# A change to a kernel

A Trainium2 kernel in raw Bass. Each change is traced through the code before it is run; then its result is given, and at the end why.

## The inputs

From the reference program:

~~~python
D_MODEL = 1024
BATCH = 1
SEQ = 128
DEPTH = 2
DEC_BATCH = 1
DEC_SEQ = 512
PAST_LEN = 128
GRID_W = 64
ROPE_BASE = 10000.0
NORM_EPS = 1e-6
Q_BLOCK = 128
F_GROUPS = 4
F_CH = 64
D_FOURIER = F_GROUPS * F_CH
DIFF_HEADS = 4
DIFF_DH = 64
D_DIFF = DIFF_HEADS * 2 * DIFF_DH
MLA_HEADS = 4
MLA_Q_RANK = 256
MLA_KV_RANK = 128
MLA_NOPE = 64
MLA_ROPE = 32
MLA_V = 64
D_MLA = MLA_HEADS * MLA_V
D_MIX = D_FOURIER + D_DIFF + D_MLA
IN_SPLITS = (D_FOURIER, D_DIFF, D_DIFF, D_DIFF, MLA_Q_RANK, MLA_KV_RANK, MLA_ROPE)
IN_COLS = sum(IN_SPLITS)
IN_OFFSETS = tuple(int(o) for o in np.cumsum(IN_SPLITS)[:-1])
N_EXPERTS = 16
EC_CAPACITY_FACTOR = 2
EXPERT_FF = 1024
N_MOD = 6
kernel_name = 'hybrid_fourier_diffattn_mla_ec_dit_step'
_drawn_inputs = setup_inputs
def setup_inputs(seed: int = 0) -> dict:
    key = jax.random.key(seed)
    ks = jax.random.split(key, 26)
    f32 = jnp.float32
    nrm = lambda k, shape, s=1.0: (jax.random.normal(k, shape, f32) * s)
    return {
        'x_prompt': nrm(ks[0], (BATCH, SEQ, D_MODEL)),
        'x_sample': nrm(ks[1], (DEC_BATCH, DEC_SEQ, D_MODEL)),
        'cache_diff_k': nrm(ks[2], (DEC_BATCH, DEPTH, PAST_LEN, DIFF_HEADS, 2 * DIFF_DH)),
        'cache_diff_v': nrm(ks[3], (DEC_BATCH, DEPTH, PAST_LEN, DIFF_HEADS, 2 * DIFF_DH)),
        'cache_mla_ckv': nrm(ks[4], (DEC_BATCH, DEPTH, PAST_LEN, MLA_KV_RANK)),
        'cache_mla_kpe': nrm(ks[5], (DEC_BATCH, DEPTH, PAST_LEN, MLA_ROPE)),
        'c': nrm(ks[6], (DEC_BATCH, D_MODEL)),
        'c_ctx': nrm(ks[7], (D_MODEL,)),
        'w_ada': nrm(ks[8], (DEPTH, D_MODEL, N_MOD * D_MODEL), 0.5 * D_MODEL ** -0.5),
        'b_ada': nrm(ks[9], (DEPTH, N_MOD * D_MODEL), 0.02),
        'g_attn': 1.0 + nrm(ks[10], (DEPTH, D_MODEL), 0.1),
        'g_ffn': 1.0 + nrm(ks[11], (DEPTH, D_MODEL), 0.1),
        'w_in': nrm(ks[12], (DEPTH, D_MODEL, IN_COLS), D_MODEL ** -0.5),
        'w_four': nrm(ks[13], (DEPTH, F_GROUPS, F_CH, F_CH), F_CH ** -0.5),
        'diff_lambda': nrm(ks[14], (DEPTH, 4, DIFF_DH), 0.1),
        'g_subln': 1.0 + nrm(ks[15], (DEPTH, 2 * DIFF_DH), 0.1),
        'g_mla_q': 1.0 + nrm(ks[16], (DEPTH, MLA_Q_RANK), 0.1),
        'w_mla_uq': nrm(ks[17], (DEPTH, MLA_Q_RANK, MLA_HEADS * (MLA_NOPE + MLA_ROPE)), MLA_Q_RANK ** -0.5),
        'g_mla_kv': 1.0 + nrm(ks[18], (DEPTH, MLA_KV_RANK), 0.1),
        'w_mla_ukv': nrm(ks[19], (DEPTH, MLA_KV_RANK, MLA_HEADS * (MLA_NOPE + MLA_V)), MLA_KV_RANK ** -0.5),
        'w_out': nrm(ks[20], (DEPTH, D_MIX, D_MODEL), D_MIX ** -0.5),
        'w_router': nrm(ks[21], (DEPTH, D_MODEL, N_EXPERTS), D_MODEL ** -0.5),
        'w_e_gate': nrm(ks[22], (DEPTH, N_EXPERTS, D_MODEL, EXPERT_FF), D_MODEL ** -0.5),
        'w_e_up': nrm(ks[23], (DEPTH, N_EXPERTS, D_MODEL, EXPERT_FF), D_MODEL ** -0.5),
        'w_e_down': nrm(ks[24], (DEPTH, N_EXPERTS, EXPERT_FF, D_MODEL), EXPERT_FF ** -0.5),
        'g_final': 1.0 + nrm(ks[25], (D_MODEL,), 0.1),
    }
def setup_inputs(seed=0):
    import zlib
    import numpy as np
    out = dict(_drawn_inputs(seed))
    spreads = {}
    factors = {'cache_mla_ckv': 7.161, 'cache_mla_kpe': 8.0, 'g_subln': 2.681, 'g_mla_q': 8.0}
    for name, (base, spread) in spreads.items():
        noise = np.random.default_rng([zlib.crc32(name.encode()), seed]).standard_normal(out[name].shape)
        drawn = base * np.exp(spread * noise) if base else spread * noise
        out[name] = jnp.asarray(drawn.astype(out[name].dtype))
    for name, factor in factors.items():
        out[name] = (out[name] * factor).astype(out[name].dtype)
    return out
~~~

## The kernel

This version passes the check below. Parts that the changes do not touch are left out, as marked.

~~~python
from contextlib import ExitStack
import numpy as np
import concourse.bass as bass
from concourse import mybir
F32 = mybir.dt.float32
F32R = mybir.dt.float32r
ALU = mybir.AluOpType
ACT = mybir.ActivationFunctionType
AX = mybir.AxisListType
P = 128
D = 1024
KD = D // P
DEPTH = 2
CTX, LAT, PAST = 128, 512, 128
TOK = CTX + LAT
NB = TOK // P
KEYS = LAT + PAST
GRID_W = 64
ROPE_BASE = 10000.0
EPS = 1e-6
HEADS = 4
DH = 64
NOPE, ROPE, VDIM = 64, 32, 64
QM = NOPE + ROPE
F_CH = 64
E_N = 16
PAIRS = E_N // 2
CAP = 2 * LAT // E_N
CAPX = 2 * CTX // E_N
SLOT_TOK = CAP + CAPX
N_MOD = 6
# ... lines 32 to 42 left out
K_ID, K_ROTD, K_ROTM = 0, 128, 256
K_ROPED = K_ROTM + QM
K_ROPEM = K_ROPED + 2 * LAT
# ... lines 46 to 54 left out
GROUPS_OF_PAIR = [(0, GATE, 0), (0, UP, 0), (0, GATE, 1), (0, UP, 1), (1, GATE, 0), (1, UP, 0), (1, GATE, 1), (1, UP, 1),
                  (0, DOWN, 0), (0, DOWN, 1), (1, DOWN, 0), (1, DOWN, 1)]
PIECES = 4
YE_AT = 5664
SPLIT_AT = 10144
ARENA = SPLIT_AT + 4 * KD * 2 * SLOT_TOK
XROW = 32
# ... lines 62 to 68 left out
    def __init__(self, sem, per, setup=0, step=1):
        self.sem, self.per, self.setup, self.step = sem, per, setup, step
    def at(self, turn, k):
        return turn * (self.per * self.step) + (self.setup + k) * self.step
def build(nc, a):
    ctx = ExitStack()
    with ctx:
        def sb(name, shape):
            return ctx.enter_context(nc.sbuf_tensor(name, shape, F32))
        def signal(name, per, setup=0, step=1):
            return Signal(ctx.enter_context(nc.semaphore(name)), per, setup, step)
        def reused(first, *later):
            for name, shape, dt in (first, *later):
                with nc.sbuf_tensor(name, shape, dt) as t:
                    yield t
        xT = sb("xT", [P, KD, TOK])
        consts = sb("consts", [P, K_W])
        ones = sb("ones", [P, P])
        scr = sb("scr", [P, 2, TOK])
        rstd, back = reused(("rstd", [P, TOK], F32), ("back", [P, LAT], F32R))
        ctx.enter_context(nc.sbuf_tensor("rstd_place", [P, TOK], F32))
        rope_a = sb("rope_a", [P, 2, LAT])
        vec_rows = sb("vec_rows", [N_VEC, P])
        vecT = sb("vecT", [P, N_VEC])
        mod = sb("mod", [P, N_MOD * KD, 2])
# ... lines 94 to 108 left out
        chanw = sb("chanw", [P, 2, 2, P])
        k_rows = sb("k_rows", [P, HEADS * P])
# ... lines 111 to 120 left out
        gates = sb("gates", [SLOT_TOK, 2])
        ring, ring_lo = reused(("ring", [P, RING, KD, 512], F32), ("ring_lo", [P, RING, KD, 512], F32R))
        ctx.enter_context(nc.sbuf_tensor("ring_place", [P, RING, KD, 512], F32))
        hT, w_hi = reused(("hT", [P, KD, TOK], F32), ("w_hi", [P, PIECES, 2, 512], F32R))
        ctx.enter_context(nc.sbuf_tensor("hT_place", [P, KD, TOK], F32))
        with nc.sbuf_tensor("arena", [P, ARENA], F32) as arena:
            pass
        ctx.enter_context(nc.sbuf_tensor("arena_front", [P, YE_AT], F32))
        ye_hi, yex, ye_lo = (ctx.enter_context(nc.sbuf_tensor(n, [P, D], F32R)) for n in ("ye_hi", "yex", "ye_lo"))
        backx = ctx.enter_context(nc.sbuf_tensor("backx", [P, CTX], F32R))
        ctx.enter_context(nc.sbuf_tensor("arena_middle", [P, SPLIT_AT - YE_AT - 3 * D - CTX], F32))
        xs_hi, xs_lo = (ctx.enter_context(nc.sbuf_tensor(n, [P, KD, 2, SLOT_TOK], F32R)) for n in ("xs_hi", "xs_lo"))
        hm_hi, hm_lo = (ctx.enter_context(nc.sbuf_tensor(n, [P, 2, KD, SLOT_TOK], F32R)) for n in ("hm_hi", "hm_lo"))
        def region(at, *dims):
            n = int(np.prod(dims))
            v = arena[:, at:at + n]
            if len(dims) == 2:
                v = v.rearrange("p (a b) -> p a b", a=dims[0])
            if len(dims) == 3:
                v = v.rearrange("p (a b c) -> p a b c", a=dims[0], b=dims[1])
            return v
        qT = region(0, HEADS, TOK)
        kT = region(2560, HEADS, CTX + KEYS)
        v_rows = region(5632, NB, HEADS * P)
        vm_rows = region(5632, NB + 1, HEADS * VDIM)
        ckvT = region(8192, CTX + KEYS)
        kpeT = region(8960, CTX + KEYS)
        y_mla = region(9728, 2, TOK)
        probs = region(11008, 2, 2, TOK)
        cqT = region(11008, 2, TOK)
        chan_rows = region(11008, NB, 2, 2 * P)
        probsT = region(13568, 2, NB, P)
        zfT = region(13568, 2, TOK)
        ckv_rows = region(14848, P)
        kpe_rows = region(14976, ROPE)
        dprod = region(15008, 2, DH)
        yT = hT
# ... lines 158 to 169 stand in the diff
        cond_rows = region(0, P)[0:3 * KD, :]
        cond_e = region(P, P)[0:2 * KD, :]
        x_rows = hT[:, :, :].rearrange("p a b -> p (a b)").rearrange("p (b d) -> p b d", b=NB)
        ident = consts[:, K_ID:K_ID + P]
        rot_diff = consts[:, K_ROTD:K_ROTD + P]
        rot_mla = consts[:, K_ROTM:K_ROTM + QM]
        cos_d, sin_d = consts[:, K_ROPED:K_ROPED + LAT], consts[:, K_ROPED + LAT:K_ROPED + 2 * LAT]
        cos_m, sin_m = consts[:, K_ROPEM:K_ROPEM + LAT], consts[:, K_ROPEM + LAT:K_ROPEM + 2 * LAT]
        iota = consts[:, K_IOTA:K_IOTA + CAP]
        eps = consts[:, K_EPS:K_EPS + 1]
        S = [ctx.enter_context(nc.psum_tensor(f"S{i}", [P, 1024], F32)) for i in range(2)]
        T = ctx.enter_context(nc.psum_tensor("T", [P, 1024], F32))
        U = ctx.enter_context(nc.psum_tensor("U", [P, 1024], F32))
        lat_bank = [T[:, 0:512], T[:, 512:1024]]
        ctx_bank = [U[:, 0:512], U[:, 512:1024]]
        sum_lat, sum_ctx = S[0][:, 0:512], S[0][:, 512:512 + CTX]
        rot_bank = S[1][:, 0:512]
        misc_bank = S[1][:, 512:1024]
# ... lines 188 to 219 left out
        mix_ps, mix_sb = signal("mix_ps", KD), signal("mix_sb", KD)
        outs_done = signal("outs_done", OUTS, 0, 16)
        lg_ps, lg_shift, lg_exp, aff_rows = (signal(n, 1) for n in ("lg_ps", "lg_shift", "lg_exp", "aff_rows"))
        aff_ps, pos_done, pr_ps = (signal(n, 1) for n in ("aff_ps", "pos_done", "pr_ps"))
        pr_sb = signal("pr_sb", 1, 1)
        hr_ps, hr_v, hr_a = signal("hr_ps", NB), signal("hr_v", NB), signal("hr_a", NB)
        pick_done, lg_rows, xg_rows = (signal(n, 1) for n in ("pick_done", "lat_rows_sb", "ctx_rows_sb"))
# ... lines 227 to 233 stand in the diff
        silu_done, hm_done = signal("silu_done", 4), signal("hm_done", 4)
        th_ps, hh_done, hl_done = signal("th_ps", 2), signal("hh_done", 2), signal("hl_done", 2)
        t_clear = signal("t_clear", 1)
        ye0_hi, ye0_lo = signal("ye0_hi", 2), signal("ye0_lo", 2)
        ye1_hi, rows_done = signal("ye1_hi", 2), signal("rows_done", 1)
        add_ps, add_sb = signal("add_ps", KD), signal("add_sb", KD, 1)
# ... lines 240 to 245 left out
        def _(sp):
# ... lines 247 to 253 left out
            with sp.Fori(0, DEPTH) as l:
# ... lines 255 to 267 left out
                def load(i, src, last_read):
# ... lines 269 to 271 left out
                    rows = src.rearrange("(k p) n -> p k n", p=P)
                    n = rows.shape[2]
                    sp.dma_start(ring[:, i % RING, :, 0:n], rows).then_inc(slot_in[i % RING].sem, 16)
# ... lines 275 to 285 left out
                def small_weights():
# ... lines 287 to 294 left out
                    for j in range(4):
                        half = (j % 2) * F_CH
# ... lines 297 to 310 left out
                def expert_piece(pair, j):
                    later, j = divmod(j, PAIR_CHUNKS)
                    i, matrix, half = GROUPS_OF_PAIR[j]
# ... lines 314 to 329 left out
        def _(g):
# ... lines 331 to 334 left out
            g.memset(pos_rows[:, :, E_N:E_N + 2], -1.0).then_inc(fill_done.sem, 1)
# ... lines 336 to 345 left out
        def _(pe):
# ... lines 347 to 349 left out
            pe.sem_inc(gr_ps.sem, RING)
            pe.sem_inc(piece_ps.sem, PIECES - 1)
# ... lines 352 to 359 left out
            pe.transpose(misc_bank[:, 0:3 * KD], cond_rows[:, :], ident[0:3 * KD, 0:3 * KD]).then_inc(cond_ps.sem, 1)
# ... lines 361 to 373 left out
            def wide_norm(l, which):
                for k in range(KD):
# ... lines 376 to 378 left out
                    pe.matmul(sum_ctx, ones[:, :], scr[:, k % 2, 0:CTX], **flags).then_inc(sq_used.sem, 1)
            with pe.Fori(0, DEPTH) as l:
                turn = l * (LAYER_CHUNKS // RING * 16)
                pe.wait_ge(vec_in.sem, vec_in.at(l + 1, 0))
                pe.transpose(misc_bank[:, 0:N_VEC], vec_rows[:, :], ident[0:N_VEC, 0:N_VEC]).then_inc(vec_ps.sem, 1)
# ... lines 384 to 421 left out
                for u, c0, m in ((0, 0, P), (1, P, P), (2, 2 * P, P), (3, C_END - C_CQ - QM, QM)):
                    lat, cx = unit_banks(u)
# ... lines 424 to 436 left out
                pe.transpose(misc_bank[0:QM, P:2 * P], cache_kpe[:, :], ident).then_inc(tr_ps.sem, 1)
# ... lines 438 to 443 left out
                for h in range(HEADS):
                    u = 4 + h
                    lat, cx = unit_banks(u)
# ... lines 447 to 452 left out
                for h in range(HEADS):
                    u = 8 + h
                    lat, _ = unit_banks(u)
# ... lines 456 to 471 left out
                pe.transpose(misc_bank[:, P:P + ROPE], kpeT[NOPE:QM, 0:P], ident[NOPE:QM, NOPE:QM]).then_inc(tr_ps.sem, 1)
# ... lines 473 to 475 left out
                def scores(it):
                    kind, h, b = ITS[it]
                    k0, nk = key_cols(b)
                    for comp, g in enumerate(groups(it)):
                        if g % GROUPS >= 2:
                            pe.wait_ge(exp_done.sem, exp_done.at(l, g - 1))
                        rows = slice(0, QM) if kind == "mla" else slice(comp * DH, (comp + 1) * DH)
# ... lines 483 to 497 left out
                def apply_probs(it):
# ... lines 499 to 504 left out
                    for j, kb in enumerate(blocks):
                        if kind == "mla":
                            half = (h % 2) * VDIM
# ... lines 508 to 526 left out
                for c, u0 in ((CH_Q, 12), (CH_K, 16)):
                    w = slot(turn, c)
                    for h in range(HEADS):
                        u = u0 + h
                        lat, cx = unit_banks(u)
# ... lines 532 to 546 left out
                for j in range(2):
                    lat, cx = unit_banks(20 + j)
# ... lines 549 to 575 left out
                for j in range(2):
                    lat, cx = S[0][:, 0:512], ctx_bank[1][:, 0:CTX]
                    if j == 0:
                        lat, cx = U[:, 0:512], S[0][:, 512:512 + CTX]
                    pe.wait_ge(fa_sb.sem, fa_sb.at(l, NB))
                    for part in range(2):
                        cols = slice(part * P, (part + 1) * P)
# ... lines 583 to 585 left out
                    for part in range(2):
                        cols = slice(part * P, (part + 1) * P)
# ... lines 588 to 601 left out
                for c in range(2):
                    w = slot(turn, CH_OUT + c)
                    for m in range(4):
                        n = 4 * c + m
                        if n >= 2:
                            pe.wait_ge(mix_sb.sem, mix_sb.at(l, n - 1))
# ... lines 608 to 611 left out
                pe.wait_ge(mix_sb.sem, mix_sb.at(l, KD))
# ... lines 613 to 634 left out
                for b in range(NB):
                    mm = pe.transpose(T[:, b * E_N:(b + 1) * E_N], pos[:, b * P:(b + 1) * P], ident[0:E_N, 0:E_N])
                mm.then_inc(pr_ps.sem, 1)
                def gather_lat(u):
                    pe.wait_ge(pick_done.sem, pick_done.at(u, 1))
                    for half in range(2):
                        for b in range(4):
                            mm = pe.matmul(U[:, half * 512:(half + 1) * 512], pick[:, b, :],
                                           h_rows[:, b + 1, half * 512:(half + 1) * 512], start=(b == 0), stop=(b == 3))
                    mm.then_inc(gl_ps.sem, 1)
                def gather_ctx(u):
                    pe.wait_ge(lg_rows.sem, lg_rows.at(u, 1))
                    for half in range(2):
                        mm = pe.matmul(U[0:2 * CAPX, half * 512:(half + 1) * 512], pickx[:, :],
                                       h_rows[:, 0, half * 512:(half + 1) * 512], start=True, stop=True)
                    mm.then_inc(gx_ps.sem, 1)
                def turn_lat(u):
                    pe.wait_ge(xg_rows.sem, xg_rows.at(u, 1))
                    for k in range(KD):
                        mm = pe.transpose(U[:, k * P:(k + 1) * P], slot_rows[:, k * P:(k + 1) * P], ident)
                    mm.then_inc(tl_ps.sem, 1)
# ... lines 656 to 662 stand in the diff
                pe.wait_ge(hr_a.sem, hr_a.at(l, NB))
                gather_lat(u)
# ... lines 665 to 678 stand in the diff
                    def group(g, between={}):
                        i, matrix, half = GROUPS_OF_PAIR[g]
                        if matrix == DOWN:
                            out = T[0:SLOT_TOK, half * 512:(half + 1) * 512]
                        else:
                            out = S[half][0:SLOT_TOK, matrix * 512:(matrix + 1) * 512]
                        for piece in range(PIECES):
                            n = g * PIECES + piece
                            pe.wait_ge(lo_done.sem, lo_done.at(t, n + 1))
                            for kk in range(2):
                                k = 2 * piece + kk
                                x_hi = hm_hi[:, i, k, :] if matrix == DOWN else xs_hi[:, k, i, :]
                                x_lo = hm_lo[:, i, k, :] if matrix == DOWN else xs_lo[:, k, i, :]
                                w_low = ring_lo[:, g % RING, k, :]
                                pe.matmul(out, x_lo, w_hi[:, piece, kk, :], start=(k == 0), stop=False)
                                pe.matmul(out, x_hi, w_hi[:, piece, kk, :], start=False, stop=False)
# ... lines 695 to 701 stand in the diff
                            c0 = (j // 4) * 512 + (j % 4) * SLOT_TOK
# ... lines 703 to 710 stand in the diff
                        for b in range(4):
                            pe.matmul(out[0:CAP, :], pick[:, b, i * CAP:(i + 1) * CAP], cur_gate[:, b + 1, i:i + 1],
                                      start=(b == 0), stop=(b == 3))
# ... lines 714 to 735 stand in the diff
                    turn_ctx(u)
                    group(9)
                    pe.wait_ge(hl_done.sem, hl_done.at(t, 2))
                    pe.wait_ge(ye0_lo.sem, ye0_lo.at(t, 1))
                    group(10)
                    pe.wait_ge(sel_done.sem, sel_done.at(t, 1))
                    pe.matmul(U[:, 0:LAT], sel[:, :, :].rearrange("e i c -> e (i c)"), pos[:, CTX:TOK], start=True, stop=True)
                    pe.matmul(U[:, 512:512 + CTX], selx[:, :, :, :].rearrange("e a i c -> e (a i c)"), pos[:, 0:CTX],
                              start=True, stop=True).then_inc(place_ps.sem, 1)
                    pe.wait_ge(ye0_lo.sem, ye0_lo.at(t, 2))
                    group(11)
# ... lines 747 to 753 stand in the diff
            for b in range(NB):
                if b >= 2:
                    pe.wait_ge(fin_v.sem, b - 1)
                    pe.wait_ge(fin_a.sem, b - 1)
                if b == 0:
                    pe.wait_ge(rms_done.sem, rms_done.at(DEPTH, 1))
                for k in range(KD):
                    mm = pe.transpose(S[b % 2][:, k * P:(k + 1) * P], hT[:, k, b * P:(b + 1) * P], ident)
                mm.then_inc(fin_ps.sem, 1)
        @block.scalar
        def _(act):
# ... lines 765 to 772 left out
            def squares(l, which):
                for k in range(KD):
                    if k >= 2:
                        act.wait_ge(sq_used.sem, sq_used.at(l, which * KD + k - 1))
                    if which == 1:
                        act.wait_ge(mix_sb.sem, mix_sb.at(l, k + 1))
                    act.activation(scr[:, k % 2, :], xT[:, k, :], ACT.Square).then_inc(sq_done.sem, 1)
# ... lines 780 to 788 left out
            with act.Fori(0, DEPTH) as l:
                act.wait_ge(add_sb.sem, add_sb.at(l * (PAIRS + 1), 0))
                squares(l, 0)
                root(D, sq_used.sem, sq_used.at(l, KD), l, 1, rms_done.sem)
                for c in range(ADA_CHUNKS):
# ... lines 794 to 796 left out
                    act.activation(scr[:, c % 2, 0:512], lat_bank[c % 2], ACT.Copy).then_inc(adar_sb.sem, 1)
# ... lines 798 to 801 left out
                def ctx_copy(u, dst):
                    act.wait_ge(unit_ps.sem, unit_ps.at(l, u + 1))
                    m = dst.shape[0]
                    act.activation(dst, ctx_bank[u % 2][0:m, 0:dst.shape[1]], ACT.Copy).then_inc(unit_ctx.sem, 1)
                def narrow_square(n, src, lat_ready):
                    act.wait_ge(*lat_ready)
                    act.activation(scr[:, n % 2, :], src, ACT.Square).then_inc(nsq_done.sem, 1)
# ... lines 809 to 815 left out
                act.activation(kpeT[NOPE:QM, 0:CTX], ctx_bank[1][NOPE:QM, 0:CTX], ACT.Copy).then_inc(unit_ctx.sem, 1)
# ... lines 817 to 821 left out
                act.activation(kpeT[NOPE:QM, TOK:TOK + PAST], misc_bank[NOPE:QM, P:2 * P], ACT.Copy).then_inc(tr_sb.sem, 1)
# ... lines 823 to 834 left out
                act.activation(kpe_rows[:, :], misc_bank[:, P:P + ROPE], ACT.Copy).then_inc(tr_sb.sem, 1)
# ... lines 836 to 862 left out
                for b in range(NB):
                    act.wait_ge(v_ps.sem, v_ps.at(l, b + 1))
                    act.activation(v_rows[:, b, :], S[0][:, (b % 2) * 512:(b % 2 + 1) * 512], ACT.Copy).then_inc(v_sb.sem, 1)
# ... lines 866 to 873 left out
                act.activation(k_rows[:, :], misc_bank, ACT.Copy).then_inc(tr_sb.sem, 1)
                act.wait_ge(tr_sb.sem, tr_sb.at(l, 4))
                act.dma_start(a["new_diff_k"][0, l].rearrange("t h d -> t (h d)"), k_rows[:, :]).then_inc(outs_done.sem, 16)
# ... lines 877 to 895 left out
                root(D, sq_used.sem, sq_used.at(l, 2 * KD), l, 8, rms_done.sem)
# ... lines 897 to 900 left out
                for b in range(NB):
                    act.wait_ge(hr_ps.sem, hr_ps.at(l, b + 1))
                    act.activation(h_rows[:, b, 512:1024], S[b % 2][:, 512:1024], ACT.Copy).then_inc(hr_a.sem, 1)
                def copy_lat_rows(u):
                    act.wait_ge(gl_ps.sem, gl_ps.at(u, 1))
# ... lines 906 to 912 stand in the diff
                       .then_inc(xl_hi.sem, 1)
                def high_ctx(u):
                    act.wait_ge(tx_ps.sem, tx_ps.at(u, 1))
                    act.activation(xs_hi[:, :, :, CAP:SLOT_TOK],
                                   S[0][:, 0:KD * 2 * CAPX].rearrange("p (k i c) -> p k i c", k=KD, i=2), ACT.Copy)\
# ... lines 918 to 923 left out
                def out_rows(i, half, done):
                    cols = slice(half * 512, (half + 1) * 512)
                    act.activation(ye_hi[i * CAP:(i + 1) * CAP, cols], T[0:CAP, cols], ACT.Copy)
                    act.activation(yex[i * XROW:i * XROW + CAPX, cols], T[CAP:SLOT_TOK, cols], ACT.Copy)\
                       .then_inc(done.sem, 1)
                with act.Fori(0, PAIRS) as pair:
                    t = l * PAIRS + pair
                    u = l * (PAIRS + 1) + pair + 1
                    def high_pieces(g):
                        act.wait_ge(slot_in[g % RING].sem,
                                    (l * LAYER_CHUNKS + DENSE_CHUNKS + pair * PAIR_CHUNKS) * (16 // RING) + (g // RING + 1) * 16)
                        for piece in range(PIECES):
                            if piece < PIECES - 1:
                                act.wait_ge(piece_ps.sem, piece_ps.at(t, (g - 1) * (PIECES - 1) + piece + 1))
                            else:
                                act.wait_ge(gr_ps.sem, gr_ps.at(t, g))
                            act.activation(w_hi[:, piece, :, :], ring[:, g % RING, 2 * piece:2 * piece + 2, :], ACT.Copy)\
                               .then_inc(hi_done.sem, 1)
                    def silu(i, half):
                        act.wait_ge(gr_ps.sem, gr_ps.at(t, 4 * i + 2 * half + 1))
                        act.activation(hm_rows[i][0:SLOT_TOK, half * 512:(half + 1) * 512], S[half][0:SLOT_TOK, 0:512], ACT.Silu)\
                           .then_inc(silu_done.sem, 1)
                    def high_middle(i):
                        act.wait_ge(th_ps.sem, th_ps.at(t, i + 1))
                        act.activation(hm_hi[:, i, :, :].rearrange("p (b j) c -> p b (j c)", b=2),
# ... lines 949 to 960 stand in the diff
                    high_pieces(3)
                    silu(0, 1)
                    high_pieces(4)
                    high_pieces(5)
# ... lines 965 to 985 left out
            act.wait_ge(add_sb.sem, add_sb.at(DEPTH * (PAIRS + 1), 0))
            squares(DEPTH, 0)
            root(D, sq_used.sem, sq_used.at(DEPTH, KD), DEPTH, 1, rms_done.sem)
            for b in range(NB):
                act.wait_ge(fin_ps.sem, b + 1)
                act.activation(arena[:, b * D + 512:(b + 1) * D], S[b % 2][:, 512:1024], ACT.Copy).then_inc(fin_a.sem, 1)
        @block.vector
        def _(ve):
            count = [0]
            def link(ins):
                count[0] += 1
                ins.then_inc(step_v, 1)
# ... lines 998 to 1002 left out
            for k in range(KD):
                ve.wait_ge(xt_ps.sem, k + 1)
                ve.tensor_copy(xT[:, k, 0:CTX], ctx_bank[k % 2][:, 0:CTX])
                ve.tensor_copy(xT[:, k, CTX:TOK], lat_bank[k % 2]).then_inc(xt_sb.sem, 1)
            ve.wait_ge(cond_ps.sem, 1)
# ... lines 1008 to 1013 stand in the diff
                for k in range(KD):
                    ve.tensor_tensor(hT[:, k, :], xT[:, k, :], rstd[:, :], ALU.mult).then_inc(xn_done.sem, 1)
            with ve.Fori(0, DEPTH) as l:
                ve.sem_clear(step_v)
# ... lines 1018 to 1022 left out
                for c in range(ADA_CHUNKS):
                    ve.wait_ge(ada_ps.sem, ada_ps.at(l, c + 1))
                    ve.tensor_tensor(mod[:, 4 * c:4 * c + 4, :], ctx_bank[c % 2][:, 0:8].rearrange("p (m s) -> p m s", s=2),
# ... lines 1026 to 1028 left out
                for which in range(2):
                    g0 = N_MOD * KD + which * KD
                    s0 = (3 * which + 1) * KD
                    ins = ve.scalar_tensor_tensor(out=gain[:, which, :, :], in0=mod[:, s0:s0 + KD, :], scalar=1.0,
                                                  in1=vecT[:, g0:g0 + KD].unsqueeze(2).broadcast_to([P, KD, 2]),
                                                  op0=ALU.add, op1=ALU.mult)
                ins.then_inc(gain_sb.sem, 1)
# ... lines 1036 to 1045 left out
                def lat_copy(u, dst):
                    ve.wait_ge(unit_ps.sem, unit_ps.at(l, u + 1))
                    ve.tensor_copy(dst, lat_bank[u % 2][0:dst.shape[0], :]).then_inc(unit_lat.sem, 1)
                def rope_parts(u, dst, rows, cos, sin):
# ... lines 1050 to 1055 left out
                    ve.tensor_tensor(rope_a[rows, r % 2, :], z, sin[rows, :], ALU.mult).then_inc(unit_lat.sem, 1)
                    rope_n[0] += 1
                def rope_add(r, dst, rows):
                    ve.wait_ge(rope_ps.sem, rope_ps.at(l, r + 1))
                    ve.tensor_tensor(dst, rot_bank[rows, :], dst, ALU.add).then_inc(rope_sb.sem, 1)
                def narrow_scale(n, dst, g_col):
                    ve.wait_ge(nrms_done.sem, nrms_done.at(l, n + 1))
                    for j, blk in enumerate(dst):
                        ins = ve.scalar_tensor_tensor(out=blk, in0=blk, scalar=g_col[:, j:j + 1], in1=rstd[:, :],
                                                      op0=ALU.mult, op1=ALU.mult)
                    ins.then_inc(nscaled.sem, 1)
# ... lines 1067 to 1077 left out
                for h in range(HEADS):
                    ins = ve.tensor_copy(kT[NOPE:QM, h, :], kpeT[NOPE:QM, :])
                ins.then_inc(kpe_spread.sem, 1)
# ... lines 1081 to 1090 left out
                def attention(first, last):
                    for i in range(first, last + 3):
# ... lines 1093 to 1118 left out
                        if i - 3 >= first:
# ... lines 1120 to 1123 left out
                            if kind == "mla":
                                half = slice((h % 2) * VDIM, (h % 2 + 1) * VDIM)
                                ins = ve.tensor_copy(y_mla[half, h // 2, b * P:(b + 1) * P], U[half, c0:c0 + P])
                            else:
                                ins = ve.tensor_copy(yT[:, 2 + h, b * P:(b + 1) * P], U[:, c0:c0 + P])
                            ins.then_inc(o_sb.sem, 1)
# ... lines 1130 to 1140 left out
                for j in range(2):
                    lat, cx = (U[:, 0:512], S[0][:, 512:512 + CTX]) if j == 0 else (S[0][:, 0:512], ctx_bank[1][:, 0:CTX])
                    ve.wait_ge(fb_ps.sem, fb_ps.at(l, j + 1))
                    ve.tensor_copy(yT[:, j, CTX:TOK], lat)
                    ve.tensor_copy(yT[:, j, 0:CTX], cx).then_inc(fb_sb.sem, 1)
                attention(ATT_IT, 2 * ATT_IT)
# ... lines 1147 to 1161 stand in the diff
                logits = T[:, 0:NB * E_N].rearrange("p (b e) -> p b e", b=NB)
                link(ve.reduce_max(lmax[:, :], logits, AX.X))
                ve.tensor_tensor(lg[:, :, :], logits, lmax[:, :].unsqueeze(2).broadcast_to([P, NB, E_N]), ALU.subtract)\
                  .then_inc(lg_shift.sem, 1)
                ve.wait_ge(outs_done.sem, outs_done.at(l + 1, 0))
# ... lines 1167 to 1169 left out
                ve.tensor_tensor(lg[:, :, :], lg[:, :, :], lmax[:, :].unsqueeze(2).broadcast_to([P, NB, E_N]), ALU.mult)\
                  .then_inc(aff_rows.sem, 1)
                def rows_of_h(b):
                    ve.wait_ge(hr_ps.sem, hr_ps.at(l, b + 1))
                    ve.tensor_copy(h_rows[:, b, 0:512], S[b % 2][:, 0:512]).then_inc(hr_v.sem, 1)
# ... lines 1175 to 1177 left out
                ve.tensor_copy(aff[0:E_N, 0:CTX], U[0:E_N, 512:512 + CTX])
                link(ve.tensor_copy(aff[0:E_N, CTX:TOK], U[0:E_N, 0:LAT]))
                link(ve.tensor_copy(work[0:E_N, :], aff[0:E_N, :]))
                for cols, cap in ((slice(0, CTX), CAPX), (slice(CTX, TOK), CAP)):
                    for _ in range(cap // 8):
                        link(ve.max(top8[:, :], work[0:E_N, cols]))
# ... lines 1184 to 1191 left out
                ve.tensor_copy(pos_rows[:, :, 0:E_N], T[:, 0:NB * E_N].rearrange("p (b e) -> p b e", b=NB)).then_inc(pr_sb.sem, 1)
                def choose(u, first):
                    ve.wait_ge(pr_sb.sem, pr_sb.at(l, 1))
                    link(ve.tensor_copy(cur[:, :, :], pos_rows[:, :, first]))
                    for i in range(2):
                        ve.tensor_tensor(pick[:, :, i * CAP:(i + 1) * CAP], iota.unsqueeze(1).broadcast_to([P, 4, CAP]),
                                         cur[:, 1:NB, i].unsqueeze(2).broadcast_to([P, 4, CAP]), ALU.is_equal)
                    ve.tensor_tensor(pickx[:, :].rearrange("p (i c) -> p i c", i=2),
                                     iota[:, 0:CAPX].unsqueeze(1).broadcast_to([P, 2, CAPX]),
                                     cur[:, 0, :].unsqueeze(2).broadcast_to([P, 2, CAPX]), ALU.is_equal)\
                      .then_inc(pick_done.sem, 1)
                def low_lat(u):
                    ve.wait_ge(xl_hi.sem, xl_hi.at(u, 1))
                    ve.tensor_tensor(xs_lo[:, :, :, 0:CAP], U[:, :].rearrange("p (k i c) -> p k i c", k=KD, i=2),
                                     xs_hi[:, :, :, 0:CAP].bitcast(F32), ALU.subtract).then_inc(xl_lo.sem, 1)
                def low_ctx(u):
                    ve.wait_ge(xx_hi.sem, xx_hi.at(u, 1))
                    ve.tensor_tensor(xs_lo[:, :, :, CAP:SLOT_TOK],
                                     S[0][:, 0:KD * 2 * CAPX].rearrange("p (k i c) -> p k i c", k=KD, i=2),
                                     xs_hi[:, :, :, CAP:SLOT_TOK].bitcast(F32), ALU.subtract).then_inc(xx_lo.sem, 1)
                def low_rows(i, half, hi_ready):
                    ve.wait_ge(*hi_ready)
                    cols = slice(half * 512, (half + 1) * 512)
                    ve.tensor_tensor(ye_lo[i * CAP:(i + 1) * CAP, cols], T[0:CAP, cols],
                                     ye_hi[i * CAP:(i + 1) * CAP, cols].bitcast(F32), ALU.subtract)
# ... lines 1217 to 1225 stand in the diff
                low_ctx(u)
                for zeros in (ye_hi, yex, ye_lo, back, backx):
                    ve.memset(zeros[:, :].bitcast(F32), 0.0)
                ve.memset(T[0:SLOT_TOK, :], 0.0).then_inc(t_clear.sem, 1)
                with ve.Fori(0, PAIRS) as pair:
# ... lines 1231 to 1233 left out
                    count[0] = 0
                    def low_pieces(g, between={}):
                        for piece in range(PIECES):
                            ve.wait_ge(hi_done.sem, hi_done.at(t, g * PIECES + piece + 1))
                            k = slice(2 * piece, 2 * piece + 2)
# ... lines 1239 to 1245 stand in the diff
                        rows = hm_rows[i][0:SLOT_TOK, half * 512:(half + 1) * 512]
                        ve.scalar_tensor_tensor(out=rows, in0=S[half][0:SLOT_TOK, 512:1024], scalar=gates[:, i:i + 1], in1=rows,
                                                op0=ALU.mult, op1=ALU.mult).then_inc(hm_done.sem, 1)
                    def low_middle(i):
                        ve.wait_ge(hh_done.sem, hh_done.at(t, i + 1))
                        ve.tensor_tensor(hm_lo[:, i, :, :].rearrange("p (b j) c -> p b (j c)", b=2),
                                         U[:, :].rearrange("p (b n) -> p b n", b=2)[:, :, 0:4 * SLOT_TOK],
# ... lines 1253 to 1256 left out
                    low_pieces(0)
                    low_rows(1, 0, (ye1_hi.sem, ye1_hi.at(u - 1, 1)))
                    low_rows(1, 1, (ye1_hi.sem, ye1_hi.at(u - 1, 2))).then_inc(rows_done.sem, 1)
                    low_pieces(1)
                    ve.wait_ge(gate_sb.sem, gate_sb.at(t, 1))
                    choose(u, bass.ds(pair * 2 + 2, 2))
                    for copy in range(2):
                        ve.tensor_copy(selx[:, copy, :, :],
                                       ident[0:E_N, bass.ds(pair * 2, 2)].unsqueeze(2).broadcast_to([E_N, 2, XROW]))
                    ve.tensor_copy(sel[:, :, :], ident[0:E_N, bass.ds(pair * 2, 2)].unsqueeze(2).broadcast_to([E_N, 2, CAP]))\
# ... lines 1267 to 1281 stand in the diff
                    low_middle(1)
                    low_ctx(u)
                    low_rows(0, 0, (ye0_hi.sem, ye0_hi.at(t, 1))).then_inc(ye0_lo.sem, 1)
                    low_pieces(10)
                    low_rows(0, 1, (ye0_hi.sem, ye0_hi.at(t, 2))).then_inc(ye0_lo.sem, 1)
                    low_pieces(11)
                    ve.wait_ge(place_ps.sem, place_ps.at(t, 1))
                    ve.tensor_scalar(back[:, :], U[:, 0:LAT], consts[:, K_SLOT:K_SLOT + 1], None, ALU.is_equal)
                    ve.tensor_scalar(backx[:, :], U[:, 512:512 + CTX], consts[:, K_SLOTX:K_SLOTX + 1], None, ALU.is_equal)\
                      .then_inc(back_done.sem, 1)
                u = l * (PAIRS + 1) + PAIRS
# ... lines 1293 to 1299 stand in the diff
                ve.scalar_tensor_tensor(out=hT[:, k, :], in0=xT[:, k, :], scalar=condT[:, 2 * KD + k:2 * KD + k + 1],
                                        in1=rstd[:, :], op0=ALU.mult, op1=ALU.mult).then_inc(xn_done.sem, 1)
            for b in range(NB):
                ve.wait_ge(fin_ps.sem, b + 1)
                ve.tensor_copy(arena[:, b * D:b * D + 512], S[b % 2][:, 0:512]).then_inc(fin_v.sem, 1)
# ... lines 1305 to 1307 left out
_OUTS = [("y_prompt", (1, CTX, D)), ("y_sample", (1, LAT, D)), ("new_diff_k", (1, DEPTH, CTX, HEADS, 2 * DH)),
         ("new_diff_v", (1, DEPTH, CTX, HEADS, 2 * DH)), ("new_mla_ckv", (1, DEPTH, CTX, P)),
         ("new_mla_kpe", (1, DEPTH, CTX, ROPE))]
def _rope_tables(dim):
    rows = LAT // GRID_W
    row = np.repeat(np.arange(rows, dtype=np.float32), GRID_W)
    col = np.tile(np.arange(GRID_W, dtype=np.float32), rows)
# ... lines 1315 to 1317 left out
    return np.cos(ang).astype(np.float32).T, np.sin(ang).astype(np.float32).T
def _constants():
# ... lines 1320 to 1329 left out
    c[:, K_ROPED:K_ROPED + LAT] = np.tile(cos, (4, 1))
    c[:, K_ROPED + LAT:K_ROPED + 2 * LAT] = np.tile(sin, (4, 1))
    cos, sin = _rope_tables(ROPE)
    c[0:NOPE, K_ROPEM:K_ROPEM + LAT] = 1.0
    c[NOPE:QM, K_ROPEM:K_ROPEM + LAT] = np.tile(cos, (2, 1))
    c[NOPE:QM, K_ROPEM + LAT:K_ROPEM + 2 * LAT] = np.tile(sin, (2, 1))
# ... lines 1336 to 1369 left out
~~~

## The check

Each version is built for the chip and then run in the instruction-level simulator with its race detector on. The run must end, and the outputs must be finite and agree with the reference within bounds. A version can fail by a data race, a semaphore race, a deadlock, NaN or inf, wrong values, a read of memory that it has not written, or a refusal by the build. The simulator fills memory that was never written with NaN and refuses most reads of bytes that still belong to an earlier tile.

## Change 1, to the kernel above

~~~diff
--- before.py
+++ after.py
@@ -158,12 +158,13 @@
         h_rows = region(0, NB, D)
         pick = region(5120, 4, 2 * CAP)
         pickx = region(5632, 2 * CAPX)
-        slot_rows = region(YE_AT, D)
-        slotx_rows = rope_a[:, :, :].rearrange("p a b -> p (a b)")
-        hm_rows = [scr[:, :, :].rearrange("p a b -> p (a b)")[:, 0:D], region(YE_AT + 2 * D, D)]
+        slot_rows = hT[:, :, :].rearrange("p a b -> p (a b)")[:, 2 * PIECES * 512:2 * PIECES * 512 + D]
+        slotx_rows = [chanw[:, :, :, :].rearrange("p a b c -> p (a b c)"), k_rows[:, :]]
+        hm_rows = [scr[:, :, :].rearrange("p a b -> p (a b)")[:, 0:D], rope_a[:, :, :].rearrange("p a b -> p (a b)")]
         aff = region(8864, TOK)
-        sel = k_rows[0:E_N, 0:2 * CAP].rearrange("e (i c) -> e i c", i=2)
-        selx = k_rows[0:E_N, 2 * CAP:2 * CAP + 4 * XROW].rearrange("e (a i c) -> e a i c", a=2, i=2)
+        scr_end = scr[:, :, :].rearrange("p a b -> p (a b)")[0:E_N, D:D + 256]
+        sel = scr_end[:, 0:2 * CAP].rearrange("e (i c) -> e i c", i=2)
+        selx = scr_end[:, 2 * CAP:2 * CAP + 4 * XROW].rearrange("e (a i c) -> e a i c", a=2, i=2)
         pos = region(9504, TOK)[0:E_N, :]
         work = region(7840, TOK)
         mask = region(5792, TOK)
@@ -227,7 +228,8 @@
         gl_ps, gx_ps, tl_ps, tx_ps = (signal(n, 1) for n in ("gl_ps", "gx_ps", "tl_ps", "tx_ps"))
         xl_hi, xl_lo, xx_hi, xx_lo = (signal(n, 1) for n in ("xl_hi", "xl_lo", "xx_hi", "xx_lo"))
         gate_cols, gate_ps, gate_sb = (signal(n, 1) for n in ("gate_cols", "gate_ps", "gate_sb"))
-        sel_done, place_ps, back_done = (signal(n, 1) for n in ("sel_done", "place_ps", "back_done"))
+        sel_done, place_ps = (signal(n, 1) for n in ("sel_done", "place_ps"))
+        back_done = signal("back_done", 1, 1)
         hi_done, lo_done = (signal(n, 12 * PIECES) for n in ("hi_done", "lo_done"))
         piece_ps = signal("piece_ps", 12 * (PIECES - 1), PIECES - 1)
         gr_ps = signal("gr_ps", 12, RING)
@@ -656,7 +658,8 @@
                 def turn_ctx(u):
                     n = 2 * CAPX
                     for k in range(KD):
-                        mm = pe.transpose(S[0][:, k * n:(k + 1) * n], slotx_rows[0:n, k * P:(k + 1) * P], ident[0:n, 0:n])
+                        rows = slotx_rows[k // 4][0:n, k % 4 * P:(k % 4 + 1) * P]
+                        mm = pe.transpose(S[0][:, k * n:(k + 1) * n], rows, ident[0:n, 0:n])
                     mm.then_inc(tx_ps.sem, 1)
                 u = l * (PAIRS + 1)
                 pe.wait_ge(hr_v.sem, hr_v.at(l, NB))
@@ -665,14 +668,13 @@
                 gather_ctx(u)
                 turn_lat(u)
                 turn_ctx(u)
-                def scatter(v, n):
-                    if n >= 2:
-                        pe.wait_ge(add_sb.sem, add_sb.at(v, n - 1))
+                def scatter(v, n, lat, cx, ahead):
+                    if n >= ahead:
+                        pe.wait_ge(add_sb.sem, add_sb.at(v, n - ahead + 1))
                     cols = slice(n * P, (n + 1) * P)
-                    pe.matmul(lat_bank[n % 2], ye_hi[:, cols], back[:, :], start=True, stop=False)
-                    pe.matmul(lat_bank[n % 2], ye_lo[:, cols], back[:, :], start=False, stop=True)
-                    pe.matmul(ctx_bank[n % 2][:, 0:CTX], yex[:, cols], backx[:, :], start=True, stop=True)\
-                      .then_inc(add_ps.sem, 1)
+                    pe.matmul(lat, ye_hi[:, cols], back[:, :], start=True, stop=False)
+                    pe.matmul(lat, ye_lo[:, cols], back[:, :], start=False, stop=True)
+                    pe.matmul(cx, yex[:, cols], backx[:, :], start=True, stop=True).then_inc(add_ps.sem, 1)
                 with pe.Fori(0, PAIRS) as pair:
                     t = l * PAIRS + pair
                     u = l * (PAIRS + 1) + pair + 1
@@ -695,7 +697,7 @@
                                 mm = pe.matmul(out, x_hi, w_low, start=False, stop=(k == KD - 1))
                             mm.then_inc(piece_ps.sem if piece < PIECES - 1 else gr_ps.sem, 1)
                             if piece in between:
-                                scatter(u - 1, between[piece])
+                                scatter(u - 1, between[piece], T[:, 0:LAT], T[:, 512:512 + CTX], 1)
                     def turn_middle(i):
                         pe.wait_ge(hm_done.sem, hm_done.at(t, 2 * i + 2))
                         for j in range(KD):
@@ -703,8 +705,7 @@
                             mm = pe.transpose(U[:, c0:c0 + SLOT_TOK], hm_rows[i][0:SLOT_TOK, j * P:(j + 1) * P],
                                               ident[0:SLOT_TOK, 0:SLOT_TOK])
                         mm.then_inc(th_ps.sem, 1)
-                    pe.wait_ge(xx_lo.sem, xx_lo.at(u - 1, 1))
-                    group(0)
+                    pe.wait_ge(back_done.sem, back_done.at(t, 0))
                     pe.wait_ge(gate_cols.sem, gate_cols.at(t, 1))
                     for i in range(2):
                         out = U[:, 256 + i:257 + i]
@@ -714,22 +715,24 @@
                         mm = pe.matmul(out[CAP:SLOT_TOK, :], pickx[:, i * CAPX:(i + 1) * CAPX], cur_gate[:, 0, i:i + 1],
                                        start=True, stop=True)
                     mm.then_inc(gate_ps.sem, 1)
+                    pe.wait_ge(xx_lo.sem, xx_lo.at(u - 1, 1))
+                    group(0)
                     pe.wait_ge(rows_done.sem, rows_done.at(u - 1, 1))
+                    group(1, {1: 0, 3: 1})
+                    group(2, {2: 2})
+                    group(3, {1: 3})
+                    pe.wait_ge(hm_done.sem, hm_done.at(t, 1))
+                    group(4, {1: 4})
                     pe.wait_ge(gate_sb.sem, gate_sb.at(t, 1))
-                    group(1, {1: 0, 3: 1})
-                    group(2, {1: 2, 3: 3})
-                    group(3, {1: 4, 3: 5})
-                    pe.wait_ge(hm_done.sem, hm_done.at(t, 1))
-                    group(4, {0: 6, 2: 7})
-                    pe.wait_ge(add_sb.sem, add_sb.at(u - 1, KD))
                     turn_middle(0)
-                    group(5)
+                    group(5, {1: 5})
                     pe.wait_ge(hl_done.sem, hl_done.at(t, 1))
                     gather_lat(u)
-                    group(6)
+                    group(6, {1: 6})
                     gather_ctx(u)
-                    group(7)
+                    group(7, {0: 7})
                     turn_lat(u)
+                    pe.wait_ge(add_sb.sem, add_sb.at(u - 1, KD))
                     group(8)
                     pe.wait_ge(xl_lo.sem, xl_lo.at(u, 1))
                     turn_middle(1)
@@ -747,7 +750,7 @@
                 u = l * (PAIRS + 1) + PAIRS
                 pe.wait_ge(rows_done.sem, rows_done.at(u, 1))
                 for n in range(KD):
-                    scatter(u, n)
+                    scatter(u, n, lat_bank[n % 2], ctx_bank[n % 2][:, 0:CTX], 2)
                 pe.wait_ge(add_sb.sem, add_sb.at(u, KD))
             wide_norm(DEPTH, 0)
             pe.wait_ge(xn_done.sem, xn_done.at(DEPTH, KD))
@@ -906,7 +909,9 @@
                     act.activation(slot_rows, U[:, :], ACT.Copy).then_inc(lg_rows.sem, 1)
                 def copy_ctx_rows(u):
                     act.wait_ge(gx_ps.sem, gx_ps.at(u, 1))
-                    act.activation(slotx_rows[0:2 * CAPX, :], U[0:2 * CAPX, :], ACT.Copy).then_inc(xg_rows.sem, 1)
+                    for half in range(2):
+                        ins = act.activation(slotx_rows[half][0:2 * CAPX, :], U[0:2 * CAPX, half * 512:(half + 1) * 512], ACT.Copy)
+                    ins.then_inc(xg_rows.sem, 1)
                 def high_lat(u):
                     act.wait_ge(tl_ps.sem, tl_ps.at(u, 1))
                     act.activation(xs_hi[:, :, :, 0:CAP], U[:, :].rearrange("p (k i c) -> p k i c", k=KD, i=2), ACT.Copy)\
@@ -949,12 +954,12 @@
                                        U[:, :].rearrange("p (b n) -> p b n", b=2)[:, :, 0:4 * SLOT_TOK], ACT.Copy)\
                            .then_inc(hh_done.sem, 1)
                     high_pieces(0)
+                    act.wait_ge(gate_ps.sem, gate_ps.at(t, 1))
+                    act.activation(gates[:, :], U[0:SLOT_TOK, 256:258], ACT.Copy).then_inc(gate_sb.sem, 1)
                     act.wait_ge(gr_ps.sem, gr_ps.at(t, 0))
                     act.wait_ge(t_clear.sem, t_clear.at(l, 1))
                     out_rows(1, 0, ye1_hi)
                     out_rows(1, 1, ye1_hi)
-                    act.wait_ge(gate_ps.sem, gate_ps.at(t, 1))
-                    act.activation(gates[:, :], U[0:SLOT_TOK, 256:258], ACT.Copy).then_inc(gate_sb.sem, 1)
                     high_pieces(1)
                     silu(0, 0)
                     high_pieces(2)
@@ -1008,6 +1013,7 @@
             link(ve.tensor_copy(condT[:, :], misc_bank[:, 0:3 * KD]))
             ve.tensor_copy(condP[:, :, 0:2], condT[:, 0:2 * KD].rearrange("p (s k) -> p k s", s=2)).then_inc(cond_sb.sem, 1)
             ve.sem_inc(add_sb.sem, 1)
+            ve.sem_inc(back_done.sem, 1)
             ve.sem_inc(pr_sb.sem, 1)
             def normalise(l, which):
                 ve.wait_ge(rms_done.sem, rms_done.at(l, which + 1))
@@ -1147,15 +1153,15 @@
                 ve.wait_ge(o_sb.sem, o_sb.at(l, 2 * ATT_IT))
                 for h in range(HEADS):
                     narrow_scale(2 + h, [yT[:, 2 + h, :]], gsub)
-                def residual(n, gate_block):
-                    ve.scalar_tensor_tensor(out=xT[:, n, CTX:TOK], in0=lat_bank[n % 2], scalar=mod[:, gate_block + n, 1:2],
+                def residual(n, gate_block, lat, cx):
+                    ve.scalar_tensor_tensor(out=xT[:, n, CTX:TOK], in0=lat, scalar=mod[:, gate_block + n, 1:2],
                                             in1=xT[:, n, CTX:TOK], op0=ALU.mult, op1=ALU.add)
-                    return ve.scalar_tensor_tensor(out=xT[:, n, 0:CTX], in0=ctx_bank[n % 2][:, 0:CTX],
+                    return ve.scalar_tensor_tensor(out=xT[:, n, 0:CTX], in0=cx,
                                                    scalar=mod[:, gate_block + n, 0:1], in1=xT[:, n, 0:CTX],
                                                    op0=ALU.mult, op1=ALU.add)
                 for n in range(KD):
                     ve.wait_ge(mix_ps.sem, mix_ps.at(l, n + 1))
-                    residual(n, 2 * KD).then_inc(mix_sb.sem, 1)
+                    residual(n, 2 * KD, lat_bank[n % 2], ctx_bank[n % 2][:, 0:CTX]).then_inc(mix_sb.sem, 1)
                 ve.wait_ge(mix_sb.sem, mix_sb.at(l, KD))
                 normalise(l, 1)
                 ve.wait_ge(lg_ps.sem, lg_ps.at(l, 1))
@@ -1217,9 +1223,9 @@
                     at = i * XROW
                     return ve.tensor_tensor(yex[2 * XROW + at:2 * XROW + at + CAPX, cols], T[CAP:SLOT_TOK, cols],
                                             yex[at:at + CAPX, cols].bitcast(F32), ALU.subtract)
-                def add_back(v, n):
+                def add_back(v, n, lat, cx):
                     ve.wait_ge(add_ps.sem, add_ps.at(v, n + 1))
-                    residual(n, 5 * KD).then_inc(add_sb.sem, 1)
+                    residual(n, 5 * KD, lat, cx).then_inc(add_sb.sem, 1)
                 u = l * (PAIRS + 1)
                 choose(u, slice(0, 2))
                 low_lat(u)
@@ -1239,7 +1245,7 @@
                             ve.tensor_tensor(ring_lo[:, g % RING, k, :], ring[:, g % RING, k, :],
                                              w_hi[:, piece, :, :].bitcast(F32), ALU.subtract).then_inc(lo_done.sem, 1)
                             if piece in between:
-                                add_back(u - 1, between[piece])
+                                add_back(u - 1, between[piece], T[:, 0:LAT], T[:, 512:512 + CTX])
                     def middle(i, half):
                         ve.wait_ge(silu_done.sem, silu_done.at(t, 2 * i + half + 1))
                         ve.wait_ge(gr_ps.sem, gr_ps.at(t, 4 * i + 2 * half + 2))
@@ -1267,15 +1273,15 @@
                       .then_inc(sel_done.sem, 1)
                     low_pieces(2, {1: 0, 3: 1})
                     middle(0, 0)
-                    low_pieces(3, {1: 2, 3: 3})
-                    low_pieces(4, {1: 4, 3: 5})
+                    low_pieces(3, {2: 2})
+                    low_pieces(4, {1: 3})
                     middle(0, 1)
-                    low_pieces(5, {0: 6, 2: 7})
+                    low_pieces(5, {1: 4})
                     low_middle(0)
-                    low_pieces(6)
+                    low_pieces(6, {1: 5})
                     middle(1, 0)
-                    low_pieces(7)
-                    low_pieces(8)
+                    low_pieces(7, {1: 6})
+                    low_pieces(8, {0: 7})
                     middle(1, 1)
                     low_lat(u)
                     low_pieces(9)
@@ -1293,7 +1299,7 @@
                 low_rows(1, 0, (ye1_hi.sem, ye1_hi.at(u, 1)))
                 low_rows(1, 1, (ye1_hi.sem, ye1_hi.at(u, 2))).then_inc(rows_done.sem, 1)
                 for n in range(KD):
-                    add_back(u, n)
+                    add_back(u, n, lat_bank[n % 2], ctx_bank[n % 2][:, 0:CTX])
                 ve.wait_ge(add_sb.sem, add_sb.at(u, KD))
             ve.wait_ge(rms_done.sem, rms_done.at(DEPTH, 1))
             for k in range(KD):
~~~

### Trace

1. Hunks in order.
 - Views: `slot_rows` moves from arena column 5664 to hT flat 4096..5119. `slotx_rows` becomes two 512-wide views, `chanw` and `k_rows`. `hm_rows[1]` moves to `rope_a` (2*512=1024). `sel`/`selx` move to scr flat 1024..1279, partitions 0..15.
 - `back_done` gets setup 1.
 - `turn_ctx` reads the split views.
 - `scatter` takes banks and `ahead`; inside the pair loop it uses T[:,0:512] and T[:,512:640], and after the loop lat_bank/ctx_bank.
 - PE: gate matmuls move before group(0); a wait on `back_done` is new; scatters spread over groups 1..7; the `gate_sb` wait moves before `turn_middle(0)`; the `add_sb` wait for KD moves before group(8).
 - ACT: `copy_ctx_rows` split in two; the gates copy moves before `out_rows`.
 - DVE: `sem_inc(back_done)` at start; `residual`/`add_back` take banks; `add_back` calls spread over low_pieces 2..8.

2. Sizes. hT is 8*640 = 5120 fp32; w_hi is 4*2*512 = 4096. `slot_rows` is 4096..5119, ending exactly at hT's end and after w_hi. `chanw` is 2*2*128 = 512 and `k_rows` is 512; CAP = 64, CAPX = 16, SLOT_TOK = 80. scr is 1280 wide, so 1024..1279 is 256: sel 128 plus selx 4*32 = 128. `hm_rows[0]` uses scr 0..1023. All in bounds and disjoint.

3. Does hT hold live data when `copy_lat_rows` first writes it? hT (layer's normalised h) feeds the hr transposes and the router. `gather_lat(u)` on PE follows `hr_v` and `hr_a` at NB, which follow hr_ps, so all hT reads by those transposes are complete; router logits precede them through lg_ps. ACT waits `gl_ps` before writing. `w_hi` already overwrote hT 0..4095 in the same window. At the layer's end the next `normalise(l+1,0)` rewrites hT; `turn_lat` of the last pair was read before tl_ps, then xl_hi, and DVE runs `low_lat` after that. Closed.

4. `slotx_rows[0]` is `chanw`. Who else uses it? By name it holds the Fourier channel weights, written by `small_weights` or by lines left out, each layer. Its writer is unseen, and any guard for the next layer's load is not printed. If sp loads chanw for layer l+1 early, a write would meet ACT's copy of layer l. `small_weights` contains `for j in range(4): half = (j % 2) * F_CH`, which suggests block-diagonal fills of chanw by DMA into quadrants, with zeros memset elsewhere. A [P,2,2,P] buffer with 64-row halves loaded per group needs off-diagonal zeros.

5. Consider that fill. F_CH = 64, four groups, each 64x64. Part k of 128 channels holds two groups on the diagonal, so chanw's off-diagonal 64x64 blocks must be zero. The loads for j = 0..3 use `half = (j % 2) * F_CH`, writing 64 rows and presumably 64 columns each. The zeros come from somewhere: the gpsimd block prints `g.memset(pos_rows[:, :, E_N:E_N + 2], -1.0).then_inc(fill_done.sem, 1)` before the loops, with lines 331-334 left out just ahead of it, a natural home for one-time fills. If chanw is zeroed once there, change 1 leaves token rows in partitions 0..31 of chanw after layer 0, and layer 1's off-diagonal zeros are gone.

6. What does chanw's shape say? [P, 2, 2, P]: with `chan_rows = region(11008, NB, 2, 2 * P)` and `part` loops. The two axes are the channel block and either cos/sin part or similar. The DFT along channels (cos, sin) combined with w_four per group could be computed on chip into chanw: cos and sin matrices times w_four. If each layer computes chanw whole (a block copy from PSUM), zeros are rewritten; if only diagonal blocks are written, they are not. These lines are left out. Which partitions are hit: `slotx_rows[half][0:2 * CAPX, :]` is partitions 0..31, all 512 columns. An off-diagonal block at partitions 0..63, columns 64..127 lies partly inside.

7. Does the rest of the code show such a sharing of scratch with zero blocks? Other one-time fills include `ones` and `pos_rows`' two -1 columns, never overwritten in the loop (`pos_rows[:, :, 0:E_N]` only). The previous code kept chanw out of expert scratch while `k_rows` and `rope_a` were reused; k_rows and rope_a are rewritten whole per layer. That is weak evidence only, and the question remains open on unseen lines.

8. `k_rows` as `slotx_rows[1]`: k_rows is the source of ACT's `dma_start` for new_diff_k, which reads it until `outs_done`. DVE waits `outs_done.at(l + 1, 0)` before aff_rows, so before pick_done, and the gather chain gives ACT the order transitively: aff_rows, PE, pick_done, gl_ps, gx_ps. Closed. Within a pair: `sel` no longer sits in k_rows, so no clash.

9. `sel`/`selx` in scr 1024..1279. scr is also `scr[:, k % 2, :]` in `squares`, written by ACT. In-layer: ACT's squares for which=1 finish before rms_done. DVE writes sel after `gate_sb`, long after. PE reads sel before place_ps. Next layer's squares wait `add_sb`, behind place_ps. `wide_norm` reads of scr end before sq_used at 2*KD. Across pairs, DVE writes sel for t+1 after its wait on `place_ps` for t. Closed.

10. `hm_rows[1]` in rope_a. ACT writes by `silu(1,·)`; PE reads in `turn_middle(1)`. Former slotx use of rope_a is gone, so only rope stages in attention, ordered earlier. Next pair's silu(1,0) waits gr_ps of group 4, after turn_middle(1) of the previous pair on PE's in-order queue; th_ps for i=1 is awaited by ACT's `high_middle(1)` beforehand. Closed. `slot_rows` for the next pair: gl_ps of pair t+1 follows turn_lat of t in PE order, and tl_ps is awaited in `high_lat`. Closed.

11. Gates before group(0). The matmuls write U columns 256..257 in bank 0 of U. Who last read U? The previous pair's `place_ps` result in U[:, 0:512] and [:,512:640], read by DVE into back and backx; `back_done` follows. PE waits `back_done.at(t, 0)`: per 1, setup 1 gives t + 1; the initial inc gives 1 at t = 0, and t increments after t pairs. t=0 passes at 1; t=1 needs 2. Layer 1, t=8 needs 9. Setup fits. At a layer's first pair U was read by `low_lat` (xl_lo) and before that by ACT. The removed order: xx_lo wait came first. DVE runs `low_lat(u)` before `gate_cols` of pair 0 as printed (`choose`, `low_lat`, `low_ctx`, clears, then the loop), and PE waits gate_cols. gate_cols.at(t,1) is incremented on a line left out; if from another engine it need not follow low_lat.

12. That case: if `gate_cols` is a DVE copy of `cur` gates, it follows low_lat in the DVE queue; `cur_gate` copied at the loop head with `count[0] = 0` after it fits `ve.tensor_copy(cur_gate...).then_inc(gate_cols.sem, 1)`. DVE is strict FIFO, so low_lat has completed its U reads. ACT's `high_lat` read is ahead by xl_hi, which DVE awaited. pick for u-1 is written by `choose(u-1)` earlier in the same queue. The next choose waits gate_sb, so PE's pick reads are over. Closed on that reading.

13. ACT's gates copy precedes `out_rows`: gate_ps needs PE only, gate_cols only; no cycle. gates is overwritten while DVE `middle(1,1)` of the previous pair may read? back_done of t-1 follows middle in DVE order, and PE awaited it before gate_ps. Closed.

14. Scatter in T bank. T's rows 0..79 held group 11/10 results; ACT's out_rows(1,·) reads T, then low_rows(1,·) gives rows_done, awaited before group(1). Scatter n waits add_sb at n with ahead 1; n=0 waits `add_sb.at(v,0)`, i.e. 8v+1, met by the previous turn's KD. DVE counts: scatter 0 after group 1 piece 1, add_back 0 after low piece 2.1; scatter 1 (group 1 piece 3) needs add_back 0, so DVE must finish lo of group 2 piece 1 while PE stands in group 1 after piece 3. hi for group 2 pieces 0..2 waits `piece_ps` of group 1 pieces 0..2, done before scatter 1. ACT reaches high_pieces(2) through silu(0,0), which waits group 0. Passes.

15. Later ones. Scatter 2 (group 2, piece 2) needs add_back 1 after low 2.3; hi 2.3 waits gr_ps group 1, done (its inc precedes scatter 1). Scatter 3 (3.1) needs add_back 2 after lo 3.2; hi 3.2 waits piece_ps 2.2, done; ACT silu before: order `high_pieces(3); silu(0,1)`. DVE `middle(0,0)` waits gr_ps of group 1: done. Scatter 4 (4.1) needs add_back 3 after lo 4.1; hi 4.1 waits piece 3.1, done. DVE order puts it before middle(0,1); PE's group 4 waits only hm_done 1. Scatter 5 (5.1) needs add_back 4 at lo 5.1: piece 4.1; middle(0,1) needs gr 3. Scatter 6 (6.1) needs add_back 5 at lo 6.1, behind low_middle(0). Scatter 7 (7.0) needs add_back 6 at lo 7.1: hi 7.1 waits 6.1, done; middle(1,0) waits gr of group 5 and silu. Group 8 needs add_back 7 at lo 8.0: hi 8.0 waits piece 7.0. ACT's gather copies between are for gl_ps and gx_ps, done before group 7. The ring load for group 8 waits earlier groups only. No cycle.

16. Final scatter with `ahead` 2 uses U and T after back_done? rows_done at u follows DVE's back writes and low_rows, so both are ordered. n=0,1 without a wait; n=2 waits n-1. Group 8 writes T after add_back 7: ordered. Closed.

17. Weighing: deadlock and races close on printed lines. The riskiest point is `chanw` as scratch, first written by pair rows in layer 0 on partitions 0..31 and used again as weights in layer 1. If its off-diagonal zeros are set once, layer 1's Fourier output takes finite stray terms and the values are wrong. The 64-row `half` arithmetic supports diagonal-only loading but does not show where the zeros are set; the deciding lines are left out. The forecast leans to wrong values, with a pass nearly as likely.

Verdict before the run: it gives wrong values (chance of passing: 46 in 100).

### Result

The version passed the check.

## Why change 1 passed

A near version read memory that it had not written, or went out of bounds:

~~~text
RuntimeError: Attempt to read data for sbuf tensor ye_hi (id: 53) accessed memory that's potentially conflicting with
  - arena (line 126, 
~~~

From that version to this one:

~~~diff
--- before.py
+++ after.py
@@ -159,10 +159,11 @@
         pick = region(5120, 4, 2 * CAP)
         pickx = region(5632, 2 * CAPX)
-        slot_rows = region(YE_AT, D)
-        slotx_rows = rope_a[:, :, :].rearrange("p a b -> p (a b)")
-        hm_rows = [scr[:, :, :].rearrange("p a b -> p (a b)")[:, 0:D], region(YE_AT + 2 * D, D)]
+        slot_rows = hT[:, :, :].rearrange("p a b -> p (a b)")[:, 2 * PIECES * 512:2 * PIECES * 512 + D]
+        slotx_rows = [chanw[:, :, :, :].rearrange("p a b c -> p (a b c)"), k_rows[:, :]]
+        hm_rows = [scr[:, :, :].rearrange("p a b -> p (a b)")[:, 0:D], rope_a[:, :, :].rearrange("p a b -> p (a b)")]
         aff = region(8864, TOK)
-        sel = k_rows[0:E_N, 0:2 * CAP].rearrange("e (i c) -> e i c", i=2)
-        selx = k_rows[0:E_N, 2 * CAP:2 * CAP + 4 * XROW].rearrange("e (a i c) -> e a i c", a=2, i=2)
+        scr_end = scr[:, :, :].rearrange("p a b -> p (a b)")[0:E_N, D:D + 256]
+        sel = scr_end[:, 0:2 * CAP].rearrange("e (i c) -> e i c", i=2)
+        selx = scr_end[:, 2 * CAP:2 * CAP + 4 * XROW].rearrange("e (a i c) -> e a i c", a=2, i=2)
         pos = region(9504, TOK)[0:E_N, :]
         work = region(7840, TOK)
@@ -658,5 +659,6 @@
                     n = 2 * CAPX
                     for k in range(KD):
-                        mm = pe.transpose(S[0][:, k * n:(k + 1) * n], slotx_rows[0:n, k * P:(k + 1) * P], ident[0:n, 0:n])
+                        rows = slotx_rows[k // 4][0:n, k % 4 * P:(k % 4 + 1) * P]
+                        mm = pe.transpose(S[0][:, k * n:(k + 1) * n], rows, ident[0:n, 0:n])
                     mm.then_inc(tx_ps.sem, 1)
                 u = l * (PAIRS + 1)
@@ -908,5 +910,7 @@
                 def copy_ctx_rows(u):
                     act.wait_ge(gx_ps.sem, gx_ps.at(u, 1))
-                    act.activation(slotx_rows[0:2 * CAPX, :], U[0:2 * CAPX, :], ACT.Copy).then_inc(xg_rows.sem, 1)
+                    for half in range(2):
+                        ins = act.activation(slotx_rows[half][0:2 * CAPX, :], U[0:2 * CAPX, half * 512:(half + 1) * 512], ACT.Copy)
+                    ins.then_inc(xg_rows.sem, 1)
                 def high_lat(u):
                     act.wait_ge(tl_ps.sem, tl_ps.at(u, 1))
~~~

The riskiest overlap in time is `slot_rows` against `ye_hi`. `ye_hi` is declared at `YE_AT`, and the old view `region(YE_AT, D)` covers exactly its 1024 columns. The old `hm_rows[1]`, `region(YE_AT + 2 * D, D)`, covers `ye_lo` the same way.

In the kernel before the change this was safe. PE ran all eight scatters by `group(4, {0: 6, 2: 7})` and then waited `add_sb.at(u - 1, KD)` before `turn_middle(0)` and `gather_lat(u)`, so nothing still needed `ye_hi`.

Now scatters 6 and 7 stand in `group(6, {1: 6})` and `group(7, {0: 7})`, after `gather_lat(u)`. ACT writes `slot_rows` once `gl_ps` is met, while scatter 6 may still have to read `ye_hi[:, cols]` and before scatter 7 does.

The near version kept the old views, and its message names a read of `ye_hi` conflicting with `arena`. The pair is likely scatter 6 or 7 against `copy_lat_rows`; the message is cut off. The rule comes from the message: bytes written under `arena` may not be read as `ye_hi`.

This version puts `slot_rows` in `hT` at 4096 to 5119, just past `w_hi`, and `hm_rows[1]` in `rope_a`. That pushes `slotx_rows` to `chanw` and `k_rows`, and `sel`/`selx` to `scr` at 1024 to 1279.

On a chip. No chip run of this version is shown, and a pass in the simulator leaves that open.

The trace in hindsight. Step 17 went wrong. Steps 5 to 7 asked whether `chanw` needs off-diagonal zeros set once, found no line that sets them, and step 17 still made that the forecast: "The forecast leans to wrong values". The pass shows that the rows left in `chanw` by layer 0 do not spoil layer 1; how it is refilled is not printed. A suspicion resting only on unseen lines should have stayed open, with the verdict left on what steps 9 to 16 had closed.

The missed place is the old address. Step 1 records that `slot_rows` leaves arena column 5664 but never notes that `YE_AT = 5664` is where `ye_hi` starts. Setting `gather_lat(u)` before `group(6, {1: 6})` beside the removed early wait on `add_sb.at(u - 1, KD)` would have shown that the four moves follow from the longer scatter, and named the real risk. Step 14 is false where it says that n=0 waits `add_sb.at(v,0)`: with `ahead` 1 the line `if n >= ahead:` skips n=0, and scatter 0 is ordered by the `rows_done` wait before `group(1, {1: 0, 3: 1})`. Step 13 says that `gate_ps` needs only PE and `gate_cols`, but PE also waits `back_done` before the gate matmuls; DVE raises it at the end of the previous pair, so there is still no cycle. The other counts in steps 14 and 15 recheck correctly, and they name no second fault.

To carry over. When a change delays the last reader of a buffer, list every view sharing its bytes and check that each one written between the buffer's own write and that reader has been moved or waits for that reader, then check the new place's other users. A suspicion whose deciding lines are not printed should not outweigh the steps that close.
